# A change to a kernel

A Trainium2 kernel in Tile. Each change is traced through the code before it is run; then its result is given, and at the end why.

## The inputs

From the reference program:

~~~python
D_MODEL = 2048
BATCH = 1
SEQ = 256
DEPTH = 2
N_EVEN = (DEPTH + 1) // 2
N_ODD = DEPTH // 2
NORM_EPS = 1e-6
ATTN_GROUPS = ((128, 1), (512, 4), (2048, 16))
ATTN_HEADS_PER_GROUP = 8
ATTN_HEAD_DIM = 64
ATTN_BLOCK = 128
ATTN_GROUP_WIDTH = ATTN_HEADS_PER_GROUP * ATTN_HEAD_DIM
ATTN_QKV_WIDTH = 3 * len(ATTN_GROUPS) * ATTN_GROUP_WIDTH
ATTN_OUT_WIDTH = ATTN_GROUP_WIDTH
POOL_WINDOWS = (2, 4, 8, 16)
POOL_GROUP_WIDTH = D_MODEL // 16
POOL_WIDTH = len(POOL_WINDOWS) * POOL_GROUP_WIDTH
EVEN_IN_WIDTH = ATTN_QKV_WIDTH + POOL_WIDTH
EVEN_OUT_WIDTH = ATTN_OUT_WIDTH + POOL_WIDTH
SSM_EXPAND = 2
SSM_D_INNER = SSM_EXPAND * D_MODEL
SSM_HEAD_DIM = 64
SSM_HEADS = SSM_D_INNER // SSM_HEAD_DIM
SSM_GROUPS = 8
SSM_STATE = 128
SSM_CONV = 4
SSM_CHUNK = 128
SSM_CONV_DIM = SSM_D_INNER + 2 * SSM_GROUPS * SSM_STATE
SSM_IN_WIDTH = SSM_D_INNER + SSM_CONV_DIM + SSM_HEADS
FFN_HIDDEN = 4 * D_MODEL
kernel_name = "hybrid_dilated_attn_pool_ssd_adaln"
def setup_inputs(seed: int = 0) -> dict:
    key = jax.random.key(seed)
    ks = jax.random.split(key, 24)
    f32 = jnp.float32
    nrm = lambda k, shape, scale: jax.random.normal(k, shape, f32) * scale
    D = D_MODEL
    dt0 = jnp.exp(jax.random.uniform(ks[16], (N_ODD, SSM_HEADS), f32, minval=math.log(1e-3), maxval=math.log(1e-1)))
    return {
        "x": nrm(ks[0], (BATCH, SEQ, D), 1.0),
        "c": nrm(ks[1], (BATCH, D), 1.0),
        "ada_w": nrm(ks[2], (DEPTH, D, 6 * D), 0.5 * D ** -0.5),
        "ada_b": nrm(ks[3], (DEPTH, 6 * D), 0.02),
        "norm_mix": 1.0 + nrm(ks[4], (DEPTH, D), 0.02),
        "norm_ffn": 1.0 + nrm(ks[5], (DEPTH, D), 0.02),
        "ffn_w1": nrm(ks[6], (DEPTH, D, FFN_HIDDEN), D ** -0.5),
        "ffn_w2": nrm(ks[7], (DEPTH, FFN_HIDDEN, D), FFN_HIDDEN ** -0.5),
        "even_w_in": nrm(ks[8], (N_EVEN, D, EVEN_IN_WIDTH), D ** -0.5),
        "pool_w": nrm(ks[9], (N_EVEN, len(POOL_WINDOWS), POOL_GROUP_WIDTH, POOL_GROUP_WIDTH), POOL_GROUP_WIDTH ** -0.5),
        "pool_scale": 1.0 + nrm(ks[10], (N_EVEN, POOL_WIDTH), 0.02),
        "even_w_out": nrm(ks[11], (N_EVEN, EVEN_OUT_WIDTH, D), EVEN_OUT_WIDTH ** -0.5),
        "ssm_w_in": nrm(ks[12], (N_ODD, D, SSM_IN_WIDTH), D ** -0.5),
        "ssm_conv_w": nrm(ks[13], (N_ODD, SSM_CONV, SSM_CONV_DIM), SSM_CONV ** -0.5),
        "ssm_conv_b": nrm(ks[14], (N_ODD, SSM_CONV_DIM), 0.02),
        "ssm_dt_bias": dt0 + jnp.log(-jnp.expm1(-dt0)),
        "ssm_a_log": jnp.log(jax.random.uniform(ks[15], (N_ODD, SSM_HEADS), f32, minval=1.0, maxval=16.0)),
        "ssm_d": 1.0 + nrm(ks[17], (N_ODD, SSM_HEADS), 0.02),
        "ssm_norm": 1.0 + nrm(ks[18], (N_ODD, SSM_D_INNER), 0.02),
        "ssm_w_out": nrm(ks[19], (N_ODD, SSM_D_INNER, D), SSM_D_INNER ** -0.5),
        "final_norm": 1.0 + nrm(ks[20], (D,), 0.02),
    }
def setup_inputs(seed=0):
    import zlib
    import numpy as np
    out = dict(_drawn_inputs(seed))
    spreads = {}
    factors = {'norm_mix': 6.122,
     'norm_ffn': 4.403,
     'pool_scale': 8.0,
     'ssm_conv_b': 64.0,
     'ssm_d': 64.0,
     'ssm_norm': 64.0,
     'final_norm': 8.182}
    for name, (base, spread) in spreads.items():
        noise = np.random.default_rng([zlib.crc32(name.encode()), seed]).standard_normal(out[name].shape)
        drawn = base * np.exp(spread * noise) if base else spread * noise
        out[name] = __import__('jax').numpy.asarray(drawn.astype(out[name].dtype))
    for name, factor in factors.items():
        out[name] = (out[name] * factor).astype(out[name].dtype)
    return out
~~~

## The kernel

This version passes the check below. Parts that the changes do not touch are left out, as marked.

~~~python
from contextlib import ExitStack
import concourse.bass as bass
import concourse.tile as tile
from concourse import mybir
from concourse.masks import make_identity
from concourse._compat import with_exitstack
F32 = mybir.dt.float32
F32R = mybir.dt.float32r
AF = mybir.ActivationFunctionType
ALU = mybir.AluOpType
PSUM = bass.MemoryType.PSUM
DRAM = bass.MemoryType.DRAM
P = 128
T = 256
D = 2048
KT = D // P
EPS = 1e-6
GROUPS = 8
BOOST = 0
WINDOWS = (2, 4, 8, 16)
C_NMIX, C_NFFN, C_FIN, C_ADAB = 0, 32, 64, 80
C_PSCALE = C_ADAB + 192
C_CW = C_PSCALE + 4
C_CB = C_CW + 192
C_SNORM = C_CB + 48
C_DTB = C_SNORM + 32
C_ALOG = C_DTB + 1
C_SKIP = C_ALOG + 64
C_ALL = C_SKIP + 64
@with_exitstack
def trunk(ctx, tc, xT, cb, adaT, par, m0, m1, tri_in, icnt, pw_in,
          wvu, wqk, wo, sdt, sx, sz_in, swo, w1, w1w, w2, out, stop=None):
    nc = tc.nc
    V, S, G, PE, SP = nc.vector, nc.scalar, nc.gpsimd, nc.tensor, nc.sync
    const = ctx.enter_context(tc.tile_pool(name="const", bufs=1))
    wp = ctx.enter_context(tc.tile_pool(name="weights", bufs=4))
    tp = ctx.enter_context(tc.tile_pool(name="temps", bufs=2))
    sp = ctx.enter_context(tc.tile_pool(name="small", bufs=4))
    accp = ctx.enter_context(tc.tile_pool(name="accp", bufs=5, space=PSUM))
    misc = ctx.enter_context(tc.tile_pool(name="miscp", bufs=3, space=PSUM))
    dram = ctx.enter_context(tc.tile_pool(name="scratch", bufs=1, space=DRAM))
    ones = const.tile([P, P], F32, name="ones")
    V.memset(ones, 1.0)
    x = [const.tile([P, 4, T], F32, name=f"x{i}") for i in range(4)]
    crow = wp.tile([P, D], F32, name="raw")
# ... lines 46 to 48 left out
    prm = const.tile([P, C_ALL], F32, name="prm")
    SP.dma_start(prm, par)
    cond = const.tile([P, D], F32, name="cond")
    for j in range(4):
        ps = misc.tile([P, 512], F32, name="mp")
        PE.matmul(ps, ones[0:1, :], crow[0:1, j * 512:(j + 1) * 512], start=True, stop=True)
        S.activation(cond[:, j * 512:(j + 1) * 512], ps, AF.Silu)
    tri = const.tile([P, P], F32, name="tri")
    SP.dma_start(tri, tri_in)
    ident = const.tile([P, P], F32, name="ident")
    make_identity(nc, ident)
    mhalf = const.tile([P, 2], F32, name="mhalf")
    V.memset(mhalf, -0.5)
    def xk(kt):
        return x[kt // 4][:, kt % 4, :]
    def pcol(c, n=1):
        return prm[:, c:c + n]
    SH1, SC1, G1, SH2, SC2, G2 = range(6)
    acc_ada = [const.tile([P, 96], F32, name=f"ada{l}") for l in range(2)]
    mod = [[const.tile([P, KT], F32, name=f"mod{l}_{i}") for i in range(6)] for l in range(2)]
    def ada_tile(l, i, kt):
        raw = wp.tile([P, D], F32, name="raw")
        SP.dma_start(raw, adaT[l, i * KT + kt])
        V.scalar_tensor_tensor(raw, raw, 1.0, cond, op0=ALU.mult, op1=ALU.mult,
                               accum_out=acc_ada[l][:, i * KT + kt:i * KT + kt + 1])
    def ada_finish(l, i, k0, n):
        src = acc_ada[l][:, i * KT + k0:i * KT + k0 + n]
        bias = pcol(C_ADAB + l * 96 + i * KT + k0, n)
        dst = mod[l][i][:, k0:k0 + n]
        if i in (SC1, SC2):
            tmp = sp.tile([P, 4], F32, name="adatmp")
            V.scalar_tensor_tensor(tmp[:, 0:n], src, 1.0, bias, op0=ALU.add, op1=ALU.add)
            V.tensor_tensor(dst, tmp[:, 0:n], pcol((C_NMIX if i == SC1 else C_NFFN) + l * KT + k0, n), op=ALU.mult)
        else:
            V.tensor_tensor(dst, src, bias, op=ALU.add)
    def ada_jobs(l, kinds, n=4):
        jobs = []
        for k0 in range(0, KT, n):
            for kt in range(k0, k0 + n):
                for i in kinds:
                    jobs.append((l, i, kt, n if kt == k0 + n - 1 else 0))
        return jobs
    def ada_run(job):
        l, i, kt, n = job
        ada_tile(l, i, kt)
        if n:
            ada_finish(l, i, kt + 1 - n, n)
    class Feed:
        def __init__(self, jobs, slots):
            self.jobs, self.rate, self.credit = list(jobs), len(jobs) / slots, 0.0
        def tick(self):
            self.credit += self.rate
            while self.jobs and self.credit >= 1.0 - 1e-9:
                self.credit -= 1.0
                ada_run(self.jobs.pop(0))
        def drain(self, cond=lambda job: True):
            while self.jobs and cond(self.jobs[0]):
                ada_run(self.jobs.pop(0))
    feed = [Feed([], 1)]
    def load(ap, nk, width, pool=None):
        with tc.high_priority(BOOST):
            parts = load_parts(ap, nk, width, pool or wp)
        feed[0].tick()
        return parts
    def load_parts(ap, nk, width, pool):
        raw = pool.tile([P, D], F32, name="raw")
        SP.dma_start(raw[:, 0:nk * width], ap)
        parts = []
        half = max(nk // 2, 1)
        if nk == 1:
            width //= 2
        for s in range(2):
            src = raw[:, s * half * width:(s + 1) * half * width]
            hi = pool.tile([P, D // 2], F32R, name="hi")
            lo = pool.tile([P, D // 2], F32R, name="lo")
            hv, lv = hi[:, 0:half * width], lo[:, 0:half * width]
            S.activation(hv, src, AF.Copy)
            V.tensor_tensor(lv, src, hv.bitcast(F32), op=ALU.subtract)
            parts.append((hv.rearrange("p (k w) -> p k w", k=half), lv.rearrange("p (k w) -> p k w", k=half), half))
        return parts
    def mm(acc, hi, lo, r, first, last, one=False, skip=False):
        if one:
            PE.matmul(acc, hi, r[:, 0:T], start=first, stop=False, skip_group_check=skip)
            PE.matmul(acc, hi, r[:, T:2 * T], start=False, stop=False, skip_group_check=skip)
            PE.matmul(acc, lo, r[:, 0:T], start=False, stop=last, skip_group_check=skip)
        else:
            PE.matmul(acc, hi, r, start=first, stop=False)
            PE.matmul(acc[:, T:2 * T], lo, r[:, 0:T], start=False, stop=last)
    def gemm_ws(aps, rhs, width, kouter=False, one=False):
        nt = width // P
        acc = [accp.tile([P, 512], F32, name="acc") for _ in range(nt)]
        if one:
            acc = [a[:, 0:T] for a in acc]
        kt = 0
        total = sum(n for _, n in aps)
        for ap, nk in aps:
            for hi, lo, n in load(ap, nk, width):
                order = [(t, j) for j in range(n) for t in range(nt)] if kouter else [(t, j) for t in range(nt) for j in range(n)]
                for t, j in order:
                    k = kt + j
                    ts = slice(t * P, (t + 1) * P)
                    mm(acc[t], hi[:, j, ts], lo[:, j, ts], rhs(k), k == 0, k == total - 1, one)
                kt += n
        return acc
    def gemm_xs(aps, lhs, width):
        acc = [accp.tile([P, 512], F32, name="acc") for _ in range(2)]
        kt = 0
        total = sum(n for _, n in aps)
        for ap, nk in aps:
# ... lines 158 to 166 left out
        return acc
    def chunks(ap, n=4):
        return [(ap[c], n) for c in range(ap.shape[0])]
    def evac(ps, dst, parts=P):
        corr = tp.tile([P, T], F32, name="corr")
        S.activation(corr[0:parts], ps[0:parts, T:2 * T], AF.Copy)
        V.tensor_tensor(dst, ps[0:parts, 0:T], corr[0:parts], op=ALU.add)
    ssum = [None]
    late = []
    def add_square(kt, is_late=False):
        if is_late:
            sq = tp.tile([P, T], F32, name="sql", tag=("ht", "hf")[len(late) % 2])
            S.activation(sq, xk(kt), AF.Square)
            late.append(sq)
        elif ssum[0] is None:
            ssum[0] = tp.tile([P, T], F32, name="ssum", tag="ssum", bufs=1)
            S.activation(ssum[0], xk(kt), AF.Square)
        else:
            sq = tp.tile([P, T], F32, name="sq", bufs=1)
            S.activation(sq, xk(kt), AF.Square)
            V.tensor_tensor(ssum[0], ssum[0], sq, op=ALU.add)
    def rms():
        ps = misc.tile([P, 512], F32, name="mp")
        parts = [ssum[0]] + late
        for i, src in enumerate(parts):
# ... lines 192 to 196 left out
        ms = sp.tile([P, 2], F32, name="ms")
        V.tensor_scalar(ms, ps[:, 0:2], 1.0 / D, EPS, op0=ALU.mult, op1=ALU.add)
        r = sp.tile([P, 2], F32, name="r")
        G.tensor_tensor(r, ms, mhalf, op=ALU.pow)
        psr = misc.tile([P, 512], F32, name="mp")
# ... lines 202 to 204 left out
    class Hidden:
        def __init__(self, l, a, b, keep=False):
            self.l, self.a, self.b = l, a, b
            psr = rms()
            if keep:
                self.r = tp.tile([P, T], F32, name="rkeep", tag="ssum", bufs=1)
                S.activation(self.r, psr[:, 0:T], AF.Copy)
            else:
                self.r = psr[:, 0:T]
            self.h = [const.tile([P, 4, 2 * T], F32R, name=f"h{i}") for i in range(4)]
        def scaled(self, kt, t):
            V.tensor_tensor(t, xk(kt), self.r, op=ALU.mult)
            return t
        def make(self, kt, t=None):
            hf = tp.tile([P, T], F32, name="hf", tag="hf")
            hv = self(kt)
            sc, bi = mod[self.l][self.a][:, kt:kt + 1], mod[self.l][self.b][:, kt:kt + 1]
            if t is None:
                t = self.scaled(kt, tp.tile([P, T], F32, name="ht", tag="ht"))
                V.tensor_scalar(hf, t, sc, bi, op0=ALU.mult, op1=ALU.add)
                S.activation(hv[:, 0:T], hf, AF.Copy)
            else:
                S.activation(hv[:, 0:T], t, AF.Identity, bias=bi, scale=sc)
                S.activation(hf, t, AF.Identity, bias=bi, scale=sc)
            V.tensor_tensor(hv[:, T:2 * T], hf, hv[:, 0:T].bitcast(F32), op=ALU.subtract)
        def make_all(self):
            for kt in range(KT):
                self.make(kt)
            return self
        def __call__(self, kt):
            return self.h[kt // 4][:, kt % 4, :]
    def residual(ps, l, g, mt, one):
        gc = mod[l][g][:, mt:mt + 1]
        if not one:
            V.scalar_tensor_tensor(xk(mt), ps[:, T:2 * T], gc, xk(mt), op0=ALU.mult, op1=ALU.add)
        V.scalar_tensor_tensor(xk(mt), ps[:, 0:T], gc, xk(mt), op0=ALU.mult, op1=ALU.add)
    def up_wide(h, jobs):
        with tc.tile_pool(name="sweep1", bufs=4) as fp:
            acc = [accp.tile([P, 512], F32, name="acc") for _ in range(5)] + [misc.tile([P, 512], F32, name="mp") for _ in range(3)]
            for kt in range(KT):
                while jobs and jobs[0][2] <= kt:
                    ada_run(jobs.pop(0))
                h.make(kt)
                n = 0
                for hi, lo, _ in load(w1w[kt], 1, D, fp):
                    for j in range(8):
                        ts = slice(j * P, (j + 1) * P)
                        mm(acc[n // 2][:, (n % 2) * T:(n % 2 + 1) * T], hi[:, 0, ts], lo[:, 0, ts], h(kt),
                           kt == 0 and n % 2 == 0, kt == KT - 1, True, True)
                        n += 1
        return acc
    def mlp(l, wide=()):
        h = Hidden(l, SC2, SH2, keep=bool(wide))
        wacc = up_wide(h, list(wide)) if wide else None
        with tc.tile_pool(name=f"mlp{l}", bufs=2) as mp:
            ym = [mp.tile([P, 4, T], F32, name=f"ym{i}", bufs=1) for i in range(4)]
            hid = {}
            def new_hid(q, b):
                hid[q, b] = mp.tile([P, 4, 2 * T], F32R, name="hid", bufs=5)
                return hid[q, b]
            def squared_relu(src, ht, t, n):
                hi, lo = ht[:, t:t + n, 0:T], ht[:, t:t + n, T:2 * T]
                rl = mp.tile([P, n, T], F32, name="rl")
                S.activation(rl, src, AF.Relu)
                S.activation(hi, rl, AF.Square)
                r2 = mp.tile([P, n, T], F32, name="r2")
                S.activation(r2, rl, AF.Square)
                V.tensor_tensor(lo, r2, hi.bitcast(F32), op=ALU.subtract)
            def up(q, b, kouter=False):
                acc = gemm_ws(chunks(w1[l, q * 4 + b]), h, 512, kouter=kouter)
                ht = new_hid(q, b)
                for t in range(4):
                    z = mp.tile([P, 1, T], F32, name="z")
                    evac(acc[t], z[:, 0, :])
                    squared_relu(z, ht, t, 1)
            def down(q, b):
                one = q == 3 and b == 3
                acc = gemm_ws(chunks(w2[l, q, b]), lambda k: hid[q, k // 4][:, k % 4, :], 512, one=one)
                for t in range(4):
                    mt = b * 4 + t
                    yv = ym[b][:, t, :]
                    if q == 0:
                        evac(acc[t], yv)
                        continue
                    if q == 1:
                        V.scalar_tensor_tensor(xk(mt), yv, mod[l][G2][:, mt:mt + 1], xk(mt), op0=ALU.mult, op1=ALU.add)
                    residual(acc[t], l, G2, mt, one)
                    if q == 3:
                        add_square(mt, one)
            if wide:
                for b in range(4):
                    ht = new_hid(0, b)
                    for t in (0, 2):
                        squared_relu(wacc[b * 2 + t // 2].rearrange("p (n t) -> p n t", n=2), ht, t, 2)
                up(1, 0)
            else:
                h.make_all()
                for b in range(4):
                    up(0, b, kouter=(b == 0))
            for q in range(4):
                if q == 1:
                    feed[0].drain(lambda job: job[0] == l)
                for b in range(4):
                    down(q, b)
                if q < 3:
                    for b in range(1 if wide and q == 0 else 0, 4):
                        up(q + 1, b)
            feed[0].drain()
    def mixer0(jobs2):
        h = Hidden(0, SC1, SH1, keep=True)
        with tc.tile_pool(name="sweep0", bufs=3) as fp:
            vacc = [[(accp.tile([P, 512], F32, name="acc") if g * 2 + c < 5 else misc.tile([P, 512], F32, name="mp"))
                     for c in range(2)] for g in range(3)]
            uacc = [misc.tile([P, 512], F32, name="mp") for _ in range(2)]
            jobs = ada_jobs(0, (SC1, SH1), 1)
            xr = fp.tile([P, KT, T], F32, name="xr", bufs=1)
            for kt in range(KT):
                h.scaled(kt, xr[:, kt, :])
            for kt in range(KT):
                ada_run(jobs.pop(0))
                ada_run(jobs.pop(0))
                h.make(kt, xr[:, kt, :])
                parts = load(wvu[kt], 1, D, fp)
                r = h(kt)
                for blk in range(4):
                    hi, lo, _ = parts[blk // 2]
                    cs = slice((blk % 2) * 512, (blk % 2 + 1) * 512)
                    hi, lo = hi[:, 0, cs], lo[:, 0, cs]
                    if blk < 3:
                        for c in range(2):
                            ah, al = r[:, c * P:(c + 1) * P], r[:, T + c * P:T + (c + 1) * P]
                            PE.matmul(vacc[blk][c], ah, hi, start=(kt == 0), stop=False)
                            PE.matmul(vacc[blk][c], ah, lo, start=False, stop=False)
                            PE.matmul(vacc[blk][c], al, hi, start=False, stop=(kt == KT - 1))
                    else:
                        for t in range(4):
                            ts = slice(t * P, (t + 1) * P)
                            mm(uacc[t // 2][:, (t % 2) * T:(t % 2 + 1) * T], hi[:, ts], lo[:, ts], r,
                               kt == 0 and t % 2 == 0, kt == KT - 1, True, True)
        with tc.tile_pool(name="mix0", bufs=2) as mp:
            mask0 = mp.tile([P, 384], F32, name="mask0", bufs=1)
            mask1 = mp.tile([P, 768], F32, name="mask1", bufs=1)
            SP.dma_start(mask0, m0)
            SP.dma_start(mask1, m1)
            inv = mp.tile([P, 4, 16], F32, name="inv", bufs=1)
            SP.dma_start(inv, icnt)
            pw = mp.tile([P, 4, P], F32, name="pw", bufs=1)
            SP.dma_start(pw, pw_in)
            cat_a = mp.tile([P, 4, 2 * T], F32R, name="cat_a", bufs=1)
            cat_p = mp.tile([P, 4, 2 * T], F32R, name="cat_p", bufs=1)
            vt = []
            for g in range(3):
                row = []
                for c in range(2):
                    v = mp.tile([P, 512], F32, name=f"v{g}{c}", bufs=1)
                    S.activation(v, vacc[g][c], AF.Copy)
                    row.append(v)
                vt.append(row)
            for gi in range(4):
                u = mp.tile([P, 16 + T], F32, name="u")
                G.memset(u[:, 0:16], 0.0)
                S.activation(u[:, 16:], uacc[gi // 2][:, (gi % 2) * T:(gi % 2 + 1) * T], AF.Copy)
                s = u
                for j in range(gi + 1):
                    n = mp.tile([P, 16 + T], F32, name="win")
                    if j < gi:
                        G.memset(n[:, 0:16], 0.0)
                    V.tensor_tensor(n[:, 16:], s[:, 16:], s[:, 16 - (1 << j):16 + T - (1 << j)], op=ALU.add)
                    s = n
                d = mp.tile([P, T], F32, name="dif")
                V.scalar_tensor_tensor(d, s[:, 16:], 1.0 / WINDOWS[gi], u[:, 16:], op0=ALU.mult, op1=ALU.subtract)
                f = mp.tile([P, 16], F32, name="fix")
                V.tensor_tensor(f, s[:, 16:32], inv[:, gi, :], op=ALU.mult)
                V.tensor_tensor(d[:, 0:16], f, u[:, 16:32], op=ALU.subtract)
                ps = misc.tile([P, 512], F32, name="mp")
                PE.matmul(ps[:, 0:T], pw[:, gi, :], d, start=True, stop=True)
                scol = pcol(C_PSCALE + gi)
                S.activation(cat_p[:, gi, 0:T], ps[:, 0:T], AF.Copy, scale=scol)
                V.scalar_tensor_tensor(cat_p[:, gi, T:2 * T], ps[:, 0:T], scol, cat_p[:, gi, 0:T].bitcast(F32),
                                       op0=ALU.mult, op1=ALU.subtract)
            def head(pr, par, qk):
                hd = 2 * pr + par
                sl = slice(par * 64, par * 64 + 64)
                s0 = mp.tile([P, 384], F32, name="s0")
                s1 = mp.tile([P, 768], F32, name="s1")
                mx = mp.tile([P, 4], F32, name="mx")
                nb = mp.tile([P, 2], F32, name="nb")
                den = mp.tile([P, 2], F32, name="den")
                rden = mp.tile([P, 2], F32, name="rden")
                ps = misc.tile([P, 512], F32, name="mp")
                for g in range(3):
                    PE.matmul(ps[:, g * P:(g + 1) * P], qk[g][0][sl, 0:P], qk[g][1][sl, 0:P], start=True, stop=True)
                V.tensor_tensor_reduce(s0, ps[:, 0:384], mask0, scale=1.0, scalar=-3e38, op0=ALU.add, op1=ALU.max, accum_out=mx[:, 0:1])
                ps = misc.tile([P, 512], F32, name="mp")
                for g in range(2):
                    PE.matmul(ps[:, g * T:(g + 1) * T], qk[g][0][sl, P:T], qk[g][1][sl, :], start=True, stop=True)
                V.tensor_tensor_reduce(s1[:, 0:512], ps, mask1[:, 0:512], scale=1.0, scalar=-3e38, op0=ALU.add, op1=ALU.max, accum_out=mx[:, 1:2])
                ps = misc.tile([P, 512], F32, name="mp")
                PE.matmul(ps[:, 0:T], qk[2][0][sl, P:T], qk[2][1][sl, :], start=True, stop=True)
                V.tensor_tensor_reduce(s1[:, 512:768], ps[:, 0:T], mask1[:, 512:768], scale=1.0, scalar=-3e38, op0=ALU.add, op1=ALU.max, accum_out=mx[:, 2:3])
                V.tensor_scalar(nb[:, 0:1], mx[:, 0:1], -0.125, None, op0=ALU.mult)
                V.tensor_scalar(nb[:, 1:2], mx[:, 1:2], mx[:, 2:3], -0.125, op0=ALU.max, op1=ALU.mult)
                S.activation(s0, s0, AF.Exp, bias=nb[:, 0:1], scale=0.125, accum_out=den[:, 0:1])
                S.activation(s1, s1, AF.Exp, bias=nb[:, 1:2], scale=0.125, accum_out=den[:, 1:2])
                V.reciprocal(rden, den)
                S.activation(s0, s0, AF.Copy, scale=rden[:, 0:1])
                S.activation(s1, s1, AF.Copy, scale=rden[:, 1:2])
                pt = mp.tile([P, 9 * P], F32, name="pt")
                src = []
                for g in range(3):
                    src.append(s0[:, g * P:(g + 1) * P])
                    src.append(s1[:, g * T:g * T + P])
                for g in range(3):
                    src.append(s1[:, g * T + P:(g + 1) * T])
                for i0, i1 in ((0, 4), (4, 8), (8, 9)):
                    ps = misc.tile([P, 512], F32, name="mp")
                    for i in range(i0, i1):
                        PE.transpose(ps[:, (i - i0) * P:(i - i0 + 1) * P], src[i], ident)
                    w = (i1 - i0) * P
                    S.activation(pt[:, i0 * P:i1 * P], ps[:, 0:w], AF.Copy)
                o = misc.tile([P, 512], F32, name="mp")
                hs = slice(hd * 64, hd * 64 + 64)
                for g in range(3):
                    PE.matmul(o[sl, 0:T], vt[g][0][:, hs], pt[:, g * T:(g + 1) * T], start=(g == 0), stop=False)
                    PE.matmul(o[sl, P:T], vt[g][1][:, hs], pt[:, (6 + g) * P:(7 + g) * P], start=False, stop=(g == 2))
                S.activation(cat_a[sl, pr, 0:T], o[sl, 0:T], AF.Copy)
                V.tensor_tensor(cat_a[sl, pr, T:2 * T], o[sl, 0:T], cat_a[sl, pr, 0:T].bitcast(F32), op=ALU.subtract)
            feed[0] = Feed(jobs2, 31)
            tiles = []
            for b in range(6):
                acc = gemm_ws(chunks(wqk[b]), h, 512, one=True)
                for t in range(4):
                    q = mp.tile([P, T], F32, name="qk", bufs=9)
                    S.activation(q, acc[t], AF.Copy)
                    tiles.append(q)
                while len(tiles) >= 6:
                    six, tiles = tiles[:6], tiles[6:]
                    qk = [(six[0], six[1]), (six[2], six[3]), (six[4], six[5])]
                    for par in range(2):
                        head(pair[0], par, qk)
                    pair[0] += 1
            order = [(cat_p, 1), (cat_a, 0)]
            for b in range(4):
                acc = gemm_ws([(wo[b, i], 4) for _, i in order], lambda k: order[k // 4][0][:, k % 4, :], 512, one=True)
                if b == 3:
                    feed[0].drain()
                for t in range(4):
                    residual(acc[t], 0, G1, b * 4 + t, True)
                    add_square(b * 4 + t, b == 3)
    pair = [0]
    def mixer1():
        h = Hidden(1, SC1, SH1).make_all()
        with tc.tile_pool(name="mix1", bufs=2) as mp:
            acc = gemm_ws64(sdt, h)
            H = 64
            def t64(name, tag, bufs):
                return mp.tile([P, T], F32, name=name, tag=tag, bufs=bufs)[0:H]
            v, s, s2, po = (t64(n, "bc", 4) for n in ("dt_v", "dt_s", "dt_s2", "dt_po"))
            av, e, aT = (t64(n, "xs", 5) for n in ("dt_av", "dt_e", "aT"))
            corr = tp.tile([P, T], F32, name="corr")
# ... lines 465 to 478 left out
            ea = mp.tile([P, H], F32, name="ea", bufs=1)
            S.activation(ea, pcol(C_ALOG, H), AF.Exp)
            dtok, atok = [], []
            wend = mp.tile([P, H], F32, name="wend", bufs=1)
            expa = mp.tile([P, H], F32, name="expa", bufs=1)
            for c in range(2):
                ps = misc.tile([P, 512], F32, name="mp")
                PE.transpose(ps[:, 0:H], v[:, c * P:(c + 1) * P], ident[0:H, 0:H])
                dk = mp.tile([P, H], F32, name=f"dtok{c}", bufs=1)
                S.activation(dk, ps[:, 0:H], AF.Copy)
                da = mp.tile([P, H], F32, name="da")
                V.scalar_tensor_tensor(da, dk, -1.0, ea, op0=ALU.mult, op1=ALU.mult)
                ps = misc.tile([P, 512], F32, name="mp")
# ... lines 492 to 495 left out
                ak = mp.tile([P, H], F32, name=f"atok{c}", bufs=1)
# ... lines 497 to 506 left out
            a_dr = dram.tile([H, T], F32, name="a_dr")
            S.dma_start(a_dr, aT)
            def conv_silu(ps, ch, dst):
                xp = mp.tile([P, 3 + T], F32, name="xp")
                G.memset(xp[:, 0:3], 0.0)
                S.activation(xp[:, 3:], ps, AF.Copy)
                cv = mp.tile([P, T], F32, name="cv")
                S.activation(cv, xp[:, 0:T], AF.Identity, bias=pcol(C_CB + ch), scale=pcol(C_CW + ch))
                for j in range(1, 4):
                    V.scalar_tensor_tensor(cv, xp[:, j:j + T], pcol(C_CW + j * 48 + ch), cv, op0=ALU.mult, op1=ALU.add)
                S.activation(dst, cv, AF.Silu)
            def b8(ap):
                return ap.unsqueeze(2).to_broadcast([P, 8, 64])
            def v8(ap):
                return ap.rearrange("p (h e) -> p h e", h=8)
            yn = {}
            def group(g):
                bt = mp.tile([P, T], F32, name="bc", tag="bc", bufs=4)
                ct = mp.tile([P, T], F32, name="bc", tag="bc", bufs=4)
                xs = [mp.tile([P, T], F32, name="xs", tag="xs", bufs=5) for _ in range(4)]
                hs = slice(g * 8, g * 8 + 8)
                em = []
                for c in range(2):
                    a = mp.tile([P, 8, P], F32, name="em", bufs=3)
# ... lines 531 to 539 left out
                ps = misc.tile([P, 512], F32, name="mp")
                for c in range(2):
                    PE.matmul(ps[:, c * P:(c + 1) * P], bt[:, c * P:(c + 1) * P], ct[:, c * P:(c + 1) * P], start=True, stop=True)
                cbm = mp.tile([P, 2, P], F32, name="cbm")
# ... lines 544 to 546 left out
                ps = misc.tile([P, 512], F32, name="mp")
                PE.transpose(ps[:, 0:P], bt[:, 0:P], ident)
                btok = mp.tile([P, P], F32, name="btok")
# ... lines 550 to 554 left out
                xe = mp.tile([P, 512], F32, name="xe", bufs=1)
                for c in range(2):
                    ps = misc.tile([P, 512], F32, name="mp")
                    for t in range(4):
                        PE.transpose(ps[:, t * P:(t + 1) * P], xs[t][:, c * P:(c + 1) * P], ident)
                    a = mp.tile([P, 512], F32, name="xdt")
# ... lines 561 to 563 left out
                    d = mp.tile([P, 512], F32, name="xd")
# ... lines 565 to 567 left out
                ps = misc.tile([P, 512], F32, name="mp")
                PE.matmul(ps, btok, xe, start=True, stop=True)
                hin = mp.tile([P, 512], F32, name="hin", bufs=1)
                S.activation(hin, ps, AF.Copy)
                yd = xd
                for c in range(2):
                    ps = misc.tile([P, 512], F32, name="mp")
# ... lines 575 to 577 left out
                ps = misc.tile([P, 512], F32, name="mp")
                PE.matmul(ps, ct[:, P:T], hin, start=True, stop=True)
                yo = mp.tile([P, 512], F32, name="yo", bufs=1)
# ... lines 581 to 583 left out
                if g == GROUPS - 1:
                    ynt = const.tile([P, 4, 2 * T], F32R, name="h0")
                else:
                    ynt = mp.tile([P, 4, 2 * T], F32R, name="yn", bufs=3)
                yn[g] = ynt
                ss = sp.tile([P, 2], F32, name="ss")
                for c in range(2):
                    sz = mp.tile([P, 512], F32, name="sz")
# ... lines 592 to 594 left out
                ms = sp.tile([P, 2], F32, name="ms")
                V.tensor_scalar(ms, ss, 1.0 / 512, EPS, op0=ALU.mult, op1=ALU.add)
                r = sp.tile([P, 2], F32, name="r")
# ... lines 598 to 600 left out
                for t in range(4):
                    ps = misc.tile([P, 512], F32, name="mp")
                    for c in range(2):
                        PE.transpose(ps[:, c * P:(c + 1) * P], yd[c][:, t * P:(t + 1) * P], ident)
                    scol = pcol(C_SNORM + g * 4 + t)
                    S.activation(ynt[:, t, 0:T], ps[:, 0:T], AF.Copy, scale=scol)
                    V.scalar_tensor_tensor(ynt[:, t, T:2 * T], ps[:, 0:T], scol, ynt[:, t, 0:T].bitcast(F32), op0=ALU.mult, op1=ALU.subtract)
            def w_out(j):
                for b in range(4):
                    acc = gemm_ws([(swo[j, b, i], 4) for i in range(2)], lambda k: yn[2 * j + k // 4][:, k % 4, :], 512, one=True)
                    if j == 3 and b == 3:
                        feed[0].drain()
                    for t in range(4):
                        residual(acc[t], 1, G1, b * 4 + t, True)
                        if j == 3:
                            add_square(b * 4 + t, b == 3)
            for step in (0, 1, 2, "o0", 3, 4, "o1", 5, 6, 7, "o2", "o3"):
                if isinstance(step, int):
                    group(step)
                else:
                    w_out(int(step[1]))
    def gemm_ws64(ap, h):
        acc = accp.tile([P, 512], F32, name="acc")
        parts = load(ap, KT, 64)
        k = 0
        for hi, lo, n in parts:
            for j in range(n):
                r = h(k)
                PE.matmul(acc[0:64], hi[:, j, :], r, start=(k == 0), stop=False)
                PE.matmul(acc[0:64, T:2 * T], lo[:, j, :], r[:, 0:T], start=False, stop=(k == KT - 1))
                k += 1
        return acc
    for kt in range(KT):
        add_square(kt)
    jobs = ada_jobs(0, (SC2, SH2), 1)
    early = 20
    feed[0] = Feed([], 1)
    mixer0(ada_jobs(0, (G1,)) + jobs[:early])
    if stop != "mixer0":
        feed[0] = Feed(ada_jobs(0, (G2,)) + ada_jobs(1, (SC1, SH1)), 124)
        mlp(0, jobs[early:])
        if stop != "mlp0":
            feed[0] = Feed(ada_jobs(1, (G1,)) + ada_jobs(1, (SC2, SH2)), 124)
            mixer1()
            if stop != "mixer1":
                feed[0] = Feed(ada_jobs(1, (G2,)), 40)
                mlp(1)
    psr = rms()
    with tc.tile_pool(name="fin", bufs=2) as fp:
        for i in range(8):
            o = fp.tile([P, 2, T], F32, name="o", bufs=4)
            for j in range(2):
                kt = i * 2 + j
                V.scalar_tensor_tensor(o[:, j, :], xk(kt), pcol(C_FIN + kt), psr[:, 0:T], op0=ALU.mult, op1=ALU.mult)
            SP.dma_start(out[:, i * 2:(i + 1) * 2, :], o)
def layout(inputs):
    import numpy as np
    a = {k: np.asarray(v) for k, v in inputs.items()}
    f32 = np.float32
    def cols(v):
        v = v.reshape(-1)
        return v.reshape(-1, P).T
    def blocks(w, order=None, width=512, nk=4):
        if order is not None:
            w = w[:, order]
        k, n = w.shape
        w = w.reshape(k // (P * nk), nk, P, n // width, width)
        return np.ascontiguousarray(w.transpose(3, 0, 2, 1, 4)).reshape(n // width, k // (P * nk), P, nk * width)
# ... lines 669 to 672 left out
    par = np.zeros((P, C_ALL), f32)
# ... lines 674 to 687 left out
    for q0, nk in ((0, P), (P, T)):
        dist = (q0 + t)[:, None] - np.arange(nk)[None, :]
        ok = [(dist >= 0) & (dist <= 128), (dist >= 0) & (dist % 4 == 0), (dist >= 0) & (dist % 16 == 0)]
        masks.append(np.where(np.concatenate(ok, axis=1), 0.0, -1e30).astype(f32))
    r["m0"], r["m1"] = masks
    r["tri"] = (t[:, None] <= t[None, :]).astype(f32)
    ic = np.stack([1.0 / np.minimum(np.arange(16) + 1, w) for w in WINDOWS]).astype(f32)
    r["icnt"] = np.ascontiguousarray(np.broadcast_to(ic[None], (P, 4, 16)))
    r["pw"] = np.ascontiguousarray(a["pool_w"][0].transpose(1, 0, 2))
    w = a["even_w_in"][0]
    qkv = w[:, :4608].reshape(D, 3, 3, 4, P)
    r["wvu"] = np.ascontiguousarray(w[:, 3072:]).reshape(KT, P, D)
    r["wqk"] = blocks(np.ascontiguousarray(qkv[:, 0:2].transpose(0, 3, 2, 1, 4)).reshape(D, 3072))
    r["wo"] = blocks(a["even_w_out"][0])
    w = a["ssm_w_in"][0]
    r["sz"] = blocks(w[:, 0:4096])
    r["sdt"] = np.ascontiguousarray(w[:, 10240:].reshape(KT, P, 64).transpose(1, 0, 2)).reshape(P, KT * 64)
    xw = w[:, 4096:8192].reshape(D, 8, 512)
    bw = w[:, 8192:9216].reshape(D, 8, P)
    cw = w[:, 9216:10240].reshape(D, 8, P)
    bcx = np.concatenate([bw, cw, xw], axis=2).reshape(D, 8 * 768)
    r["sx"] = blocks(bcx, width=384).reshape(8, 2, 4, P, 4 * 384)
    r["swo"] = np.stack([blocks(m) for m in a["ssm_w_out"][0].reshape(4, 1024, D)])
    r["w1"] = np.stack([blocks(m) for m in a["ffn_w1"]])
    r["w1w"] = np.ascontiguousarray(a["ffn_w1"][0][:, 0:D]).reshape(KT, P, D)
    r["w2"] = np.stack([np.stack([blocks(m) for m in l.reshape(4, D, D)]) for l in a["ffn_w2"]])
    return r
_INS = ["xT", "cb", "adaT", "par", "m0", "m1", "tri", "icnt", "pw", "wvu", "wqk", "wo", "sdt", "sx", "sz", "swo", "w1", "w1w", "w2"]
def kernel(**inputs):
    import numpy as np
    import concourse.bacc as bacc
    from concourse.bass_utils import run_bass_kernel_spmd
    ins = layout(inputs)
    nc = bacc.Bacc("TRN2", target_bir_lowering=False, num_devices=1)
    arrays, args = {}, []
    for name in _INS:
        arr = np.ascontiguousarray(ins[name])
        arrays[f"in_{name}_dram"] = arr
        args.append(nc.dram_tensor(f"in_{name}_dram", arr.shape, mybir.dt.from_np(arr.dtype), kind="ExternalInput").ap())
    out = nc.dram_tensor("out_0_dram", (P, KT, T), F32, kind="ExternalOutput").ap()
    with tile.TileContext(nc) as tc:
        trunk(tc, *args, out)
    r = run_bass_kernel_spmd(nc, [arrays], core_ids=[0])
    y = r.results[0]["out_0_dram"]
    return np.ascontiguousarray(y.transpose(1, 0, 2).reshape(D, T).T)[None]
~~~

## The check

Each version is built for the chip and then run in the instruction-level simulator with its race detector on. The run must end, and the outputs must be finite and agree with the reference within bounds. A version can fail by a data race, a semaphore race, a deadlock, NaN or inf, wrong values, a read of memory that it has not written, or a refusal by the build. The simulator fills memory that was never written with NaN and refuses most reads of bytes that still belong to an earlier tile. Tile gives a tile its slot at its first write; tiles of one tag take their slots in the order in which the code first writes them, while other ready work may be reordered; a deadlock over slots is found when the kernel is built.

## Change 1, to the kernel above

~~~diff
--- before.py
+++ after.py
@@ -17,6 +17,7 @@
 EPS = 1e-6
 GROUPS = 8
 BOOST = 0
+EARLY = 16
 WINDOWS = (2, 4, 8, 16)
 C_NMIX, C_NFFN, C_FIN, C_ADAB = 0, 32, 64, 80
 C_PSCALE = C_ADAB + 192
@@ -29,7 +30,7 @@
 C_ALL = C_SKIP + 64
 @with_exitstack
 def trunk(ctx, tc, xT, cb, adaT, par, m0, m1, tri_in, icnt, pw_in,
-          wvu, wqk, wo, sdt, sx, sz_in, swo, w1, w1w, w2, out, stop=None):
+          wvq, wu, wqk, wo, sdt, sx, sz_in, swo, w1, w1w, w2, out, stop=None):
     nc = tc.nc
     V, S, G, PE, SP = nc.vector, nc.scalar, nc.gpsimd, nc.tensor, nc.sync
     const = ctx.enter_context(tc.tile_pool(name="const", bufs=1))
@@ -105,27 +106,26 @@
             while self.jobs and cond(self.jobs[0]):
                 ada_run(self.jobs.pop(0))
     feed = [Feed([], 1)]
-    def load(ap, nk, width, pool=None):
-        with tc.high_priority(BOOST):
-            parts = load_parts(ap, nk, width, pool or wp)
+    boost = [0]
+    def load(ap, nk, width):
+        with tc.high_priority(boost[0]):
+            raw = wp.tile([P, D], F32, name="raw")
+            SP.dma_start(raw[:, 0:nk * width], ap)
+            half = nk // 2
+            parts = [split(wp, raw[:, s * half * width:(s + 1) * half * width], half) for s in range(2)]
         feed[0].tick()
         return parts
-    def load_parts(ap, nk, width, pool):
-        raw = pool.tile([P, D], F32, name="raw")
-        SP.dma_start(raw[:, 0:nk * width], ap)
-        parts = []
-        half = max(nk // 2, 1)
-        if nk == 1:
-            width //= 2
-        for s in range(2):
-            src = raw[:, s * half * width:(s + 1) * half * width]
-            hi = pool.tile([P, D // 2], F32R, name="hi")
-            lo = pool.tile([P, D // 2], F32R, name="lo")
-            hv, lv = hi[:, 0:half * width], lo[:, 0:half * width]
-            S.activation(hv, src, AF.Copy)
-            V.tensor_tensor(lv, src, hv.bitcast(F32), op=ALU.subtract)
-            parts.append((hv.rearrange("p (k w) -> p k w", k=half), lv.rearrange("p (k w) -> p k w", k=half), half))
-        return parts
+    def split(pool, src, rows):
+        n = src.shape[1]
+        hi = pool.tile([P, D // 2], F32R, name="hi")[:, 0:n]
+        lo = pool.tile([P, D // 2], F32R, name="lo")[:, 0:n]
+        S.activation(hi, src, AF.Copy)
+        V.tensor_tensor(lo, src, hi.bitcast(F32), op=ALU.subtract)
+        return hi.rearrange("p (k w) -> p k w", k=rows), lo.rearrange("p (k w) -> p k w", k=rows), rows
+    def load_row(ap, pool):
+        raw = pool.tile([P, D // 2], F32, name="rawh")
+        SP.dma_start(raw, ap)
+        return split(pool, raw, 1)
     def mm(acc, hi, lo, r, first, last, one=False, skip=False):
         if one:
             PE.matmul(acc, hi, r[:, 0:T], start=first, stop=False, skip_group_check=skip)
@@ -242,16 +242,17 @@
         with tc.tile_pool(name="sweep1", bufs=4) as fp:
             acc = [accp.tile([P, 512], F32, name="acc") for _ in range(5)] + [misc.tile([P, 512], F32, name="mp") for _ in range(3)]
             for kt in range(KT):
-                while jobs and jobs[0][2] <= kt:
-                    ada_run(jobs.pop(0))
-                h.make(kt)
-                n = 0
-                for hi, lo, _ in load(w1w[kt], 1, D, fp):
+                for half in range(2):
+                    if half == 0:
+                        h.make(kt)
+                    elif jobs:
+                        ada_run(jobs.pop(0))
+                    hi, lo, _ = load_row(w1w[kt, :, half * 1024:(half + 1) * 1024], fp)
                     for j in range(8):
+                        n = half * 8 + j
                         ts = slice(j * P, (j + 1) * P)
                         mm(acc[n // 2][:, (n % 2) * T:(n % 2 + 1) * T], hi[:, 0, ts], lo[:, 0, ts], h(kt),
                            kt == 0 and n % 2 == 0, kt == KT - 1, True, True)
-                        n += 1
         return acc
     def mlp(l, wide=()):
         h = Hidden(l, SC2, SH2, keep=bool(wide))
@@ -290,7 +291,7 @@
                         V.scalar_tensor_tensor(xk(mt), yv, mod[l][G2][:, mt:mt + 1], xk(mt), op0=ALU.mult, op1=ALU.add)
                     residual(acc[t], l, G2, mt, one)
                     if q == 3:
-                        add_square(mt, one)
+                        add_square(mt, mt >= 14)
             if wide:
                 for b in range(4):
                     ht = new_hid(0, b)
@@ -310,48 +311,55 @@
                     for b in range(1 if wide and q == 0 else 0, 4):
                         up(q + 1, b)
             feed[0].drain()
-    def mixer0(jobs2):
+    @with_exitstack
+    def mixer0(ctx0, jobs2):
         h = Hidden(0, SC1, SH1, keep=True)
-        with tc.tile_pool(name="sweep0", bufs=3) as fp:
+        maskp = ctx0.enter_context(tc.tile_pool(name="maskp", bufs=1, side="right"))
+        mask0 = maskp.tile([P, 384], F32, name="mask0")
+        mask1 = maskp.tile([P, 768], F32, name="mask1")
+        inv = maskp.tile([P, 4, 16], F32, name="inv")
+        pw = maskp.tile([P, 4, P], F32, name="pw")
+        with tc.tile_pool(name="sweep0", bufs=4) as fp:
             vacc = [[(accp.tile([P, 512], F32, name="acc") if g * 2 + c < 5 else misc.tile([P, 512], F32, name="mp"))
                      for c in range(2)] for g in range(3)]
-            uacc = [misc.tile([P, 512], F32, name="mp") for _ in range(2)]
+            qacc = [misc.tile([P, 512], F32, name="mp") for _ in range(2)]
             jobs = ada_jobs(0, (SC1, SH1), 1)
             xr = fp.tile([P, KT, T], F32, name="xr", bufs=1)
             for kt in range(KT):
                 h.scaled(kt, xr[:, kt, :])
-            for kt in range(KT):
-                ada_run(jobs.pop(0))
-                ada_run(jobs.pop(0))
-                h.make(kt, xr[:, kt, :])
-                parts = load(wvu[kt], 1, D, fp)
+            def half_row(kt, half):
+                hi, lo, _ = load_row(wvq[kt, :, half * 1024:(half + 1) * 1024], fp)
                 r = h(kt)
-                for blk in range(4):
-                    hi, lo, _ = parts[blk // 2]
+                for blk in (half * 2, half * 2 + 1):
                     cs = slice((blk % 2) * 512, (blk % 2 + 1) * 512)
-                    hi, lo = hi[:, 0, cs], lo[:, 0, cs]
+                    bh, bl = hi[:, 0, cs], lo[:, 0, cs]
                     if blk < 3:
                         for c in range(2):
                             ah, al = r[:, c * P:(c + 1) * P], r[:, T + c * P:T + (c + 1) * P]
-                            PE.matmul(vacc[blk][c], ah, hi, start=(kt == 0), stop=False)
-                            PE.matmul(vacc[blk][c], ah, lo, start=False, stop=False)
-                            PE.matmul(vacc[blk][c], al, hi, start=False, stop=(kt == KT - 1))
+                            PE.matmul(vacc[blk][c], ah, bh, start=(kt == 0), stop=False)
+                            PE.matmul(vacc[blk][c], ah, bl, start=False, stop=False)
+                            PE.matmul(vacc[blk][c], al, bh, start=False, stop=(kt == KT - 1))
                     else:
                         for t in range(4):
                             ts = slice(t * P, (t + 1) * P)
-                            mm(uacc[t // 2][:, (t % 2) * T:(t % 2 + 1) * T], hi[:, ts], lo[:, ts], r,
+                            mm(qacc[t // 2][:, (t % 2) * T:(t % 2 + 1) * T], bh[:, ts], bl[:, ts], r,
                                kt == 0 and t % 2 == 0, kt == KT - 1, True, True)
+            for kt in range(KT):
+                ada_run(jobs.pop(0))
+                if kt:
+                    half_row(kt - 1, 1)
+                ada_run(jobs.pop(0))
+                h.make(kt, xr[:, kt, :])
+                half_row(kt, 0)
+            half_row(KT - 1, 1)
         with tc.tile_pool(name="mix0", bufs=2) as mp:
-            mask0 = mp.tile([P, 384], F32, name="mask0", bufs=1)
-            mask1 = mp.tile([P, 768], F32, name="mask1", bufs=1)
             SP.dma_start(mask0, m0)
             SP.dma_start(mask1, m1)
-            inv = mp.tile([P, 4, 16], F32, name="inv", bufs=1)
             SP.dma_start(inv, icnt)
-            pw = mp.tile([P, 4, P], F32, name="pw", bufs=1)
             SP.dma_start(pw, pw_in)
-            cat_a = mp.tile([P, 4, 2 * T], F32R, name="cat_a", bufs=1)
-            cat_p = mp.tile([P, 4, 2 * T], F32R, name="cat_p", bufs=1)
+            catp = ctx0.enter_context(tc.tile_pool(name="catp", bufs=1, side="right"))
+            cat_a = catp.tile([P, 4, 2 * T], F32R, name="cat_a")
+            cat_p = catp.tile([P, 4, 2 * T], F32R, name="cat_p")
             vt = []
             for g in range(3):
                 row = []
@@ -360,28 +368,6 @@
                     S.activation(v, vacc[g][c], AF.Copy)
                     row.append(v)
                 vt.append(row)
-            for gi in range(4):
-                u = mp.tile([P, 16 + T], F32, name="u")
-                G.memset(u[:, 0:16], 0.0)
-                S.activation(u[:, 16:], uacc[gi // 2][:, (gi % 2) * T:(gi % 2 + 1) * T], AF.Copy)
-                s = u
-                for j in range(gi + 1):
-                    n = mp.tile([P, 16 + T], F32, name="win")
-                    if j < gi:
-                        G.memset(n[:, 0:16], 0.0)
-                    V.tensor_tensor(n[:, 16:], s[:, 16:], s[:, 16 - (1 << j):16 + T - (1 << j)], op=ALU.add)
-                    s = n
-                d = mp.tile([P, T], F32, name="dif")
-                V.scalar_tensor_tensor(d, s[:, 16:], 1.0 / WINDOWS[gi], u[:, 16:], op0=ALU.mult, op1=ALU.subtract)
-                f = mp.tile([P, 16], F32, name="fix")
-                V.tensor_tensor(f, s[:, 16:32], inv[:, gi, :], op=ALU.mult)
-                V.tensor_tensor(d[:, 0:16], f, u[:, 16:32], op=ALU.subtract)
-                ps = misc.tile([P, 512], F32, name="mp")
-                PE.matmul(ps[:, 0:T], pw[:, gi, :], d, start=True, stop=True)
-                scol = pcol(C_PSCALE + gi)
-                S.activation(cat_p[:, gi, 0:T], ps[:, 0:T], AF.Copy, scale=scol)
-                V.scalar_tensor_tensor(cat_p[:, gi, T:2 * T], ps[:, 0:T], scol, cat_p[:, gi, 0:T].bitcast(F32),
-                                       op0=ALU.mult, op1=ALU.subtract)
             def head(pr, par, qk):
                 hd = 2 * pr + par
                 sl = slice(par * 64, par * 64 + 64)
@@ -432,25 +418,50 @@
             feed[0] = Feed(jobs2, 31)
             tiles = []
             for b in range(6):
-                acc = gemm_ws(chunks(wqk[b]), h, 512, one=True)
+                if b:
+                    acc = gemm_ws(chunks(wqk[b - 1]), h, 512, one=True)
+                else:
+                    acc = [qacc[t // 2][:, (t % 2) * T:(t % 2 + 1) * T] for t in range(4)]
                 for t in range(4):
                     q = mp.tile([P, T], F32, name="qk", bufs=9)
                     S.activation(q, acc[t], AF.Copy)
                     tiles.append(q)
                 while len(tiles) >= 6:
                     six, tiles = tiles[:6], tiles[6:]
-                    qk = [(six[0], six[1]), (six[2], six[3]), (six[4], six[5])]
                     for par in range(2):
-                        head(pair[0], par, qk)
+                        head(pair[0], par, [(six[0], six[1]), (six[2], six[3]), (six[4], six[5])])
                     pair[0] += 1
-            order = [(cat_p, 1), (cat_a, 0)]
+            acc = gemm_ws(chunks(wu), h, 512, one=True)
+            for gi in range(4):
+                u = mp.tile([P, 16 + T], F32, name="u")
+                G.memset(u[:, 0:16], 0.0)
+                S.activation(u[:, 16:], acc[gi], AF.Copy)
+                s = u
+                for j in range(gi + 1):
+                    n = mp.tile([P, 16 + T], F32, name="win")
+                    if j < gi:
+                        G.memset(n[:, 0:16], 0.0)
+                    V.tensor_tensor(n[:, 16:], s[:, 16:], s[:, 16 - (1 << j):16 + T - (1 << j)], op=ALU.add)
+                    s = n
+                d = mp.tile([P, T], F32, name="dif")
+                V.scalar_tensor_tensor(d, s[:, 16:], 1.0 / WINDOWS[gi], u[:, 16:], op0=ALU.mult, op1=ALU.subtract)
+                f = mp.tile([P, 16], F32, name="fix")
+                V.tensor_tensor(f, s[:, 16:32], inv[:, gi, :], op=ALU.mult)
+                V.tensor_tensor(d[:, 0:16], f, u[:, 16:32], op=ALU.subtract)
+                ps = misc.tile([P, 512], F32, name="mp")
+                PE.matmul(ps[:, 0:T], pw[:, gi, :], d, start=True, stop=True)
+                scol = pcol(C_PSCALE + gi)
+                S.activation(cat_p[:, gi, 0:T], ps[:, 0:T], AF.Copy, scale=scol)
+                V.scalar_tensor_tensor(cat_p[:, gi, T:2 * T], ps[:, 0:T], scol, cat_p[:, gi, 0:T].bitcast(F32),
+                                       op0=ALU.mult, op1=ALU.subtract)
+            order = [(cat_a, 0), (cat_p, 1)]
             for b in range(4):
                 acc = gemm_ws([(wo[b, i], 4) for _, i in order], lambda k: order[k // 4][0][:, k % 4, :], 512, one=True)
                 if b == 3:
                     feed[0].drain()
                 for t in range(4):
                     residual(acc[t], 0, G1, b * 4 + t, True)
-                    add_square(b * 4 + t, b == 3)
+                    add_square(b * 4 + t, b * 4 + t >= 14)
     pair = [0]
     def mixer1():
         h = Hidden(1, SC1, SH1).make_all()
@@ -613,7 +624,7 @@
                     for t in range(4):
                         residual(acc[t], 1, G1, b * 4 + t, True)
                         if j == 3:
-                            add_square(b * 4 + t, b == 3)
+                            add_square(b * 4 + t, b * 4 + t >= 14)
             for step in (0, 1, 2, "o0", 3, 4, "o1", 5, 6, 7, "o2", "o3"):
                 if isinstance(step, int):
                     group(step)
@@ -633,15 +644,17 @@
     for kt in range(KT):
         add_square(kt)
     jobs = ada_jobs(0, (SC2, SH2), 1)
-    early = 20
+    early = EARLY
     feed[0] = Feed([], 1)
     mixer0(ada_jobs(0, (G1,)) + jobs[:early])
     if stop != "mixer0":
-        feed[0] = Feed(ada_jobs(0, (G2,)) + ada_jobs(1, (SC1, SH1)), 124)
+        feed[0] = Feed(ada_jobs(0, (G2,)) + ada_jobs(1, (SC1, SH1)), 96)
         mlp(0, jobs[early:])
         if stop != "mlp0":
             feed[0] = Feed(ada_jobs(1, (G1,)) + ada_jobs(1, (SC2, SH2)), 124)
+            boost[0] = BOOST
             mixer1()
+            boost[0] = 0
             if stop != "mixer1":
                 feed[0] = Feed(ada_jobs(1, (G2,)), 40)
                 mlp(1)
@@ -696,8 +709,10 @@
     r["pw"] = np.ascontiguousarray(a["pool_w"][0].transpose(1, 0, 2))
     w = a["even_w_in"][0]
     qkv = w[:, :4608].reshape(D, 3, 3, 4, P)
-    r["wvu"] = np.ascontiguousarray(w[:, 3072:]).reshape(KT, P, D)
-    r["wqk"] = blocks(np.ascontiguousarray(qkv[:, 0:2].transpose(0, 3, 2, 1, 4)).reshape(D, 3072))
+    qk = np.ascontiguousarray(qkv[:, 0:2].transpose(0, 3, 2, 1, 4)).reshape(D, 3072)
+    r["wvq"] = np.concatenate([w[:, 3072:4608], qk[:, 0:512]], axis=1).reshape(KT, P, D)
+    r["wqk"] = blocks(qk[:, 512:])
+    r["wu"] = blocks(w[:, 4608:])[0]
     r["wo"] = blocks(a["even_w_out"][0])
     w = a["ssm_w_in"][0]
     r["sz"] = blocks(w[:, 0:4096])
@@ -712,7 +727,7 @@
     r["w1w"] = np.ascontiguousarray(a["ffn_w1"][0][:, 0:D]).reshape(KT, P, D)
     r["w2"] = np.stack([np.stack([blocks(m) for m in l.reshape(4, D, D)]) for l in a["ffn_w2"]])
     return r
-_INS = ["xT", "cb", "adaT", "par", "m0", "m1", "tri", "icnt", "pw", "wvu", "wqk", "wo", "sdt", "sx", "sz", "swo", "w1", "w1w", "w2"]
+_INS = ["xT", "cb", "adaT", "par", "m0", "m1", "tri", "icnt", "pw", "wvq", "wu", "wqk", "wo", "sdt", "sx", "sz", "swo", "w1", "w1w", "w2"]
 def kernel(**inputs):
     import numpy as np
     import concourse.bacc as bacc
~~~

### Trace

1. The hunks, in order.
- `EARLY = 16` replaces `early = 20`; `boost` is set to `BOOST` (0) around `mixer1`.
- The inputs `wvu` and `wqk` become `wvq`, `wu` and `wqk`.
- `load` loses its pool argument. `split` and `load_row` are new, with `rawh` [128,1024] F32 and hi/lo [128,1024] F32R.
- `up_wide` reads half rows, with one ada job per second half.
- `add_square` is late for tiles 14 and 15 only, at three places.
- `mixer0`: `maskp` and `catp` go on the right side; `sweep0` has bufs=4; `qacc` replaces `uacc`; `half_row` is skewed by half a trip. The pooling block moves after the heads, fed by `gemm_ws(chunks(wu))`; `order` is swapped.
- Feed slots for `mlp(0)` go from 124 to 96. `layout` and `_INS` follow.

2. Weight layout. `wvq` joins columns 3072:4608 (1536 wide) with `qk[:, 0:512]`, giving 2048 and [16,128,2048]. In `half_row`, blocks 0 to 2 are V and block 3 is Q/K. `blocks(qk[:, 512:])` has 2560 columns, so 5 blocks, read as `wqk[b - 1]` for b=1..5. `blocks(w[:, 4608:])[0]` is [4,128,2048], which `chunks` turns into four pieces. `_INS` and the signature both give wvq, wu, wqk. The four tiles of b=0 are the same Q/K columns as the old first block. The layout agrees.

3. `split` arithmetic. For `load`, `half = nk // 2`: nk=4, width=512 gives src of 1024 columns and rows=2; nk=16, width=64 gives 512 columns and rows=8. For `load_row`, 1024 columns and rows=1 make `hi[:, 0, cs]` valid. hi is written by S from F32, and lo by V with both inputs in SBUF from partition 0. These operands are legal.

4. PSUM in `sweep0`. `vacc` takes five `acc` and one `mp`; `qacc` takes two `mp`, 8 banks in all. Does start clear a neighbouring group's bits? In `qacc[t // 2]`, start is true only at kt=0 with even t. The Trainium skill's PSUM page says a first_mm clears bits over the whole bank; the odd t then finds them clear and overwrites, and even t's bits, set after the clear, still accumulate. At kt=1..15 no start is given. `half_row(kt, 0)` and `half_row(kt, 1)` are each traced with kt rising, so every group sees kt in order 0..15, those of half 1 ending with `half_row(KT - 1, 1)`. Closed.

5. Does the skew disturb the sweep's modulation? Trip 0 runs SC1 0 and SH1 0, then `h.make(0, ...)`, then half 0. Trip 7 runs SC1 7, half 1 of row 6, SH1 7, make(7). Trip 15 runs jobs 30 and 31 before make(15). Both columns are written first each time.

6. SBUF space at `sweep0`, per partition.
- const: ones 512, x 16384, prm 677*4=2708, cond 8192, tri and ident 1024, acc_ada 768, mod 768, h 32768, mhalf small: about 63150.
- weights: 4*(8192+4096+4096)=65536. temps: corr 2048, ssum 1024, sq 1024, ht 2048, hf 2048 = 8192. small: a few hundred.
- sweep0: 4*(4096*3)+16384=65536. maskp: 1536+3072+256+2048=6912.
- The sum is near 210000 against about 208 KiB. Padding and omitted tiles could eat some of the roughly 3000 left, but the printed sizes fit.

7. Lifetime of the right-hand pools. `maskp` opens before `sweep0`, `catp` inside `mix0`; both close with `ctx0` after `mix0`, in stack order on their own side. cat_a's halves are written by all eight heads and cat_p's by the pooling loop before `order` is read. `order = [(cat_a, 0), (cat_p, 1)]` pairs k=0..3 with `wo[b, 0]` and k=4..7 with `wo[b, 1]`; cat_a still meets `wo[b, 0]` and cat_p `wo[b, 1]`, as before.

8. Banks after the sweep. The V copies release `vacc`, and the four q copies of b=0 release both `qacc` banks. By the first `head`, at b=1 with 8 tiles, misc is free. qk has nine slots: 8 live, 6 consumed, 2 left, then 6 again. The heads release before the next needs. No cycle is seen.

9. Late squares. Tiles 14 and 15 take tags `ht` and `hf`, two slots each; 0..13 go through `ssum`. `rkeep` shares the one-slot `ssum` tag, but its last reader, `h.scaled`, precedes the next `ssum` write. All sixteen are still summed once.

10. Which modulation columns exist when `up_wide` starts? `ada_jobs(0, (SC2, SH2), 1)` yields 32 jobs: SC2 0, SH2 0, SC2 1, SH2 1, and so on, with job index 2*kt for SC2 and 2*kt+1 for SH2. `mixer0` receives `jobs[:early]`, 16 jobs, and drains them at b == 3. That covers kt 0..7. `mlp(0, jobs[early:])` gets 16, renumbered so kt uses 2*(kt-8) and 2*(kt-8)+1.

11. Does one job per trip keep ahead of `h.make(kt)`? The removed lines were `while jobs and jobs[0][2] <= kt: ada_run(jobs.pop(0))`, which forced both. The new loop makes at half 0 and pops at half 1, so kt jobs have run before make(kt).
- kt=0..7: columns come from `mixer0`.
- kt=8: needs 0 and 1; 8 have run.
- kt=12: needs 8 and 9; 12 have run.
- kt=14: needs 12 and 13; 14 have run, the last being 13.
- kt=15: needs 14 and 15; 15 have run, the last being 14.
Job 15 is (0, SH2, 15). It is popped at kt=15, half 1, after `h.make(15)`.

12. Could another line write that column first? `mod[0][SH2]` is written only by `ada_finish` for l=0, i=SH2. With n=1 each call writes one column. The `mlp(0)` feed holds G2 of layer 0 and SC1/SH1 of layer 1. So `mod0_3[:, 15:16]` has no writer before `V.tensor_scalar(hf, t, sc, bi, ...)`. Tile orders the later write behind the earlier traced read, so reordering cannot save it. The tile already has its slot from the earlier columns, so no missing slot stops the build.

13. What does the read give? The const tile has a name and slot of its own, so its column holds the NaN fill and no earlier tile's bytes. hf becomes NaN, then `hv[:, 0:T]` and its residue at kt=15. Those feed every accumulator of `up_wide`, which reach `squared_relu` and then x.

14. The remaining feed. 96 slots for 48 jobs gives rate 0.5; G2 of layer 0 is drained at q == 1 before its use, and the rest at the end. Nothing further is found.

15. Weighing. The missing SH2 column at kt=15 is certain on every schedule. The space sum is the only earlier danger, and the printed sizes fit. The cause is a column read one job too early. Since the simulator fills such bytes with NaN and refuses only bytes of an earlier tile, the failure is expected to appear as NaN in `mlp(0)`, with a report as an unwritten read the nearest alternative.

Verdict before the run: it produces NaN or inf (chance of passing: 4 in 100).

### Result

The version read memory that it had not written, or went out of bounds.

~~~text
RuntimeError: Attempt to read data for sbuf tensor mod0_3_116 (id: 22) accessed memory that's uninitialized
~~~

## Trying a fix

Step 11 found this fault. `mod0_3` is `mod[0][SH2]`, since SH2 is 3; its column 15 waits for job 15, popped after `h.make(15)`. The repair must run every job due by `kt` before the make. A guard there holds for any `EARLY`; raising `EARLY` to 17 would rest on the count.

~~~diff
--- before.py
+++ after.py
@@ -245,4 +245,6 @@
                 for half in range(2):
                     if half == 0:
+                        while jobs and jobs[0][2] <= kt:
+                            ada_run(jobs.pop(0))
                         h.make(kt)
                     elif jobs:
~~~

At kt=0..14 the first remaining job is for a later tile, so the guard pops nothing. At kt=15 it runs (0, SH2, 15) before the make, and half 1 finds the list empty. No tile, pool or PSUM group is added; one `raw` allocation moves by half a trip. The remaining risk is a later fault in `mlp(0)` or beyond that the first stop hid, but steps 9 and 14 found none there. Chance of passing: 91 in 100.

The patched version passed the check.

The run confirms that the guard cures the order: (0, SH2, 15) now comes before `h.make(15)`, and no later fault showed; the patched version was not run on a chip. The pop in half 1 and `EARLY = 16` stay. What it gives up is one job's place: at kt=15 half 1 has nothing left to run.

## Why change 1 failed

The deciding rule comes from the message: the simulator refuses most reads of uninitialized bytes, this one among them, even in a tile that has its slot. The kernel before the change was protected by `while jobs and jobs[0][2] <= kt:`, which tied the jobs run to the tile about to be made, whatever number `mixer0` had run ahead.

A chip would be harmed (not run): by the code, the bias is read before its only write, so stale bytes would be added as the shift in the kt=15 tile of h.

The trace in hindsight. The cause was right, but the failure was forecast as NaN, while the run stopped at the read itself. Steps 10 to 12 decided it, and the recount agrees.

Step 13 is false at "hf becomes NaN": the read was refused, so no value propagated. Step 15 is false at "refuses only bytes of an earlier tile": the message refuses a never-written part of a tile with its own slot.

The build fitted, which settles step 6's doubt about space; its printed sizes leave under 4 KiB, and it counts the small pool only as a few hundred bytes. Step 9's single count of the squares rests partly on the left-out lines of `rms`; the patched version passed with the late squares as the change set them.

To carry over. When a loop that runs producer jobs until a trip's needs are met becomes one job per trip, compare jobs finished with jobs needed at every trip, here tightest at the last, for the given number run ahead; in this checker a shortfall that leaves bytes never written mostly stops at the unwritten read.
